# A change to a kernel

A Trainium2 kernel in raw Bass. Each change is traced through the code before it is run; then its result is given, and at the end why.

## The inputs

From the reference program:

~~~python
D_MODEL = 1024
BATCH = 1
SEQ = 256
DEPTH = 2
CHUNK = 64
Q_BLOCK = 128
EPS = 1e-6
N_MOD = 6
MLA_HEADS = 8
MLA_NOPE = 64
MLA_ROPE = 32
MLA_V = 64
Q_LORA = 256
KV_LORA = 128
ROPE_BASE = 10000.0
SB_HEADS = 8
SB_HEAD_DIM = 64
MLA_WIDTH = MLA_HEADS * MLA_V
SB_WIDTH = SB_HEADS * SB_HEAD_DIM
MIX_WIDTH = MLA_WIDTH + SB_WIDTH
IN_COLS = Q_LORA + KV_LORA + MLA_ROPE + 3 * SB_WIDTH
SPLIT_POINTS = (Q_LORA, Q_LORA + KV_LORA, Q_LORA + KV_LORA + MLA_ROPE,
                Q_LORA + KV_LORA + MLA_ROPE + SB_WIDTH,
                Q_LORA + KV_LORA + MLA_ROPE + 2 * SB_WIDTH)
D_FF = 2560
N_EXPERTS = 8
TOP_K = 2
D_FF_EXPERT = 3584
N_DENSE = (DEPTH + 1) // 2
N_MOE = DEPTH // 2
kernel_name = 'hymba_mla_stickbreaking_moe_adaln_chunk_causal'
_drawn_inputs = setup_inputs
def setup_inputs(seed: int = 0) -> dict:
    key = jax.random.key(seed)
    ks = jax.random.split(key, 24)
    f32 = jnp.float32
    def nrm(k, shape, scale):
        return jax.random.normal(k, shape, f32) * scale
    def gain(k, shape):
        return 1.0 + 0.1 * jax.random.normal(k, shape, f32)
    offset = jax.random.randint(ks[2], (BATCH, 1), 0, 64) * CHUNK
    positions = (offset + jnp.arange(SEQ, dtype=jnp.int32)[None, :]).astype(jnp.int32)
    return {
        'x': nrm(ks[0], (BATCH, SEQ, D_MODEL), 1.0),
        'c': nrm(ks[1], (BATCH, D_MODEL), 1.0),
        'positions': positions,
        'w_ada': nrm(ks[3], (DEPTH, D_MODEL, N_MOD * D_MODEL), 0.5 * D_MODEL ** -0.5),
        'b_ada': nrm(ks[4], (DEPTH, N_MOD * D_MODEL), 0.02),
        'g_mix': gain(ks[5], (DEPTH, D_MODEL)),
        'g_ffn': gain(ks[6], (DEPTH, D_MODEL)),
        'w_in': nrm(ks[7], (DEPTH, D_MODEL, IN_COLS), D_MODEL ** -0.5),
        'g_q_lat': gain(ks[8], (DEPTH, Q_LORA)),
        'w_uq': nrm(ks[9], (DEPTH, Q_LORA, MLA_HEADS * (MLA_NOPE + MLA_ROPE)), Q_LORA ** -0.5),
        'g_kv_lat': gain(ks[10], (DEPTH, KV_LORA)),
        'w_ukv': nrm(ks[11], (DEPTH, KV_LORA, MLA_HEADS * (MLA_NOPE + MLA_V)), KV_LORA ** -0.5),
        'g_grp_mla': gain(ks[12], (DEPTH, MLA_WIDTH)),
        'g_grp_sb': gain(ks[13], (DEPTH, SB_WIDTH)),
        'w_out': nrm(ks[14], (DEPTH, MIX_WIDTH, D_MODEL), MIX_WIDTH ** -0.5),
        'w_ff_gate': nrm(ks[15], (N_DENSE, D_MODEL, D_FF), D_MODEL ** -0.5),
        'w_ff_up': nrm(ks[16], (N_DENSE, D_MODEL, D_FF), D_MODEL ** -0.5),
        'w_ff_down': nrm(ks[17], (N_DENSE, D_FF, D_MODEL), D_FF ** -0.5),
        'w_router': nrm(ks[18], (N_MOE, D_MODEL, N_EXPERTS), D_MODEL ** -0.5),
        'b_router': nrm(ks[19], (N_MOE, N_EXPERTS), 0.01),
        'w_ex_gate': nrm(ks[20], (N_MOE, N_EXPERTS, D_MODEL, D_FF_EXPERT), D_MODEL ** -0.5),
        'w_ex_up': nrm(ks[21], (N_MOE, N_EXPERTS, D_MODEL, D_FF_EXPERT), D_MODEL ** -0.5),
        'w_ex_down': nrm(ks[22], (N_MOE, N_EXPERTS, D_FF_EXPERT, D_MODEL), D_FF_EXPERT ** -0.5),
        'g_final': gain(ks[23], (D_MODEL,)),
    }
def setup_inputs(seed=0):
    import zlib
    import numpy as np
    out = dict(_drawn_inputs(seed))
    spreads = {}
    factors = {'g_q_lat': 3.918, 'b_router': 7.861}
    for name, (base, spread) in spreads.items():
        noise = np.random.default_rng([zlib.crc32(name.encode()), seed]).standard_normal(out[name].shape)
        drawn = base * np.exp(spread * noise) if base else spread * noise
        out[name] = __import__('jax').numpy.asarray(drawn.astype(out[name].dtype))
    for name, factor in factors.items():
        out[name] = (out[name] * factor).astype(out[name].dtype)
    return out
~~~

## The kernel

This version passes the check below. Parts that the changes do not touch are left out, as marked.

~~~python
from contextlib import ExitStack
from itertools import islice
import numpy as np
import concourse.bass as bass
from concourse import mybir
ALU = mybir.AluOpType
ACT = mybir.ActivationFunctionType
AX = mybir.AxisListType
F32 = mybir.dt.float32
F32R = mybir.dt.float32r
I32 = mybir.dt.int32
U32 = mybir.dt.uint32
P = 128
EPS = 1e-6
CHUNK = 64
MASKED = -1e30
ROPE_BASE = 10000.0
EXP_LN = "natural_log_exp_and_others"
ABSENT = 4096.0
RAW = 7
SPLIT = 3
UNIT = 2048
TURN = (6.28125, float(np.float32(0.0019350051879882812)), float(2 * np.pi - 6.28125 - 0.0019350051879882812))
ROUND = 12582912.0
PI_IN = 3.1415925
def trunk_kernel(nc, x_in, c_in, positions, w_ada, b_ada, g_mix, g_ffn, w_in, g_q_lat, w_uq, g_kv_lat,
                 w_ukv, g_grp_mla, g_grp_sb, w_out, w_ff_gate, w_ff_up, w_ff_down, w_router, b_router,
                 w_ex_gate, w_ex_up, w_ex_down, g_final, out):
    L, D, _ = w_ada.shape
    T = x_in.shape[1]
    G = T // P
    KD = D // P
    QL, KVL = g_q_lat.shape[1], g_kv_lat.shape[1]
    MW, SW = g_grp_mla.shape[1], g_grp_sb.shape[1]
    HD = 64
    H = SW // HD
    QW = w_uq.shape[2] // H
    RO = QW - HD
    RH = RO // 2
    LAT = QL + KVL + RO
    FF = w_ff_gate.shape[2]
    E, FE = w_ex_gate.shape[1], w_ex_gate.shape[3]
    FC, EC = FF // 512, FE // 512
# ... lines 44 to 46 left out
    def end(name, use):
        ends[name] = sum(s[3] == use for s in stream)
    def k_rows(w, half, c0, n):
        return w[half * 512:(half + 1) * 512, c0:c0 + n].rearrange("(k p) n -> p k n", p=P)
    def add_ada(l, c, half):
        stream.append((k_rows(w_ada[l], half, c * 512, 512), 4, 512, "dve"))
    def add_cols(name, w, c0, n):
        for half in range(2):
            stream.append((k_rows(w, half, c0, n), 4, n, "split"))
        end(name, "split")
    def add_ff(kind, c, half):
        if kind == "down":
            r0 = c * 512 + half * 256
            stream.append((w_ff_down[0][r0:r0 + 256, :].rearrange("(k p) n -> p k n", p=P), 2, 1024, "split"))
        else:
            w = w_ff_gate if kind == "gate" else w_ff_up
            stream.append((k_rows(w[0], half, c * 512, 512), 4, 512, "split"))
        if half == 1:
            end((kind, c), "split")
    def ffn_order(chunks):
        o = []
        for c in range(chunks):
            o += [("gate", c, 0), ("gate", c, 1), ("up", c, 0), ("up", c, 1)]
            if c > 0:
                o += [("down", c - 1, 0), ("down", c - 1, 1)]
        return o + [("down", chunks - 1, 0), ("down", chunks - 1, 1)]
    order = ffn_order(EC)
    ff_order = ffn_order(FC)
    chunks = [(0, c) for c in range(12)] + [(1, c) for c in (0, 1, 2, 3, 6, 7, 8, 9, 4, 5, 10, 11)]
    IN_FF = range(10, 20)
    ada_units = [(l, c, half) for l, c in chunks for half in range(2)]
    FF_FIRST = 3
    ff_ada = {j: 1 for j in range(FF_FIRST, len(ff_order) - 1) if j % 4}
    ff_ada[FF_FIRST] = 2
    for u in ada_units[:8]:
        add_ada(*u)
    for l in range(L):
        ada = iter(ada_units[8:2 * IN_FF.start] if l == 0 else ada_units[2 * IN_FF.stop:])
        def add_next_ada(n):
            for u in islice(ada, n):
                add_ada(*u)
        def add_half(w, c0, n, half):
            stream.append((k_rows(w, half, c0, n), 4, n, "split"))
# ... lines 90 to 132 left out
    NU = len(order)
    at = {u: j for j, u in enumerate(order)}
    def sb_heads(i):
        return [i, i + 2, i + 4, i + 6] if i < 2 else [4 * ((i - 2) // 2) + (i - 2) % 2 + a for a in (0, 2)]
    assert NU % RAW == 0 and NU % SPLIT == 0
    with ExitStack() as ctx:
        def sb(name, shape, dt=F32, where=None):
            return (where or ctx).enter_context(nc.sbuf_tensor(name, shape, dt))
        def sem(name):
            return ctx.enter_context(nc.semaphore(name))
        bank = [ctx.enter_context(nc.psum_tensor(f"bank{i}", [P, 512], F32)) for i in range(8)]
# ... lines 144 to 159 left out
        before = sb("before", [P, P])
# ... lines 161 to 171 left out
        ring_sum = sb("ring_sum", [P, 2, 512])
# ... lines 173 to 207 left out
        ff_sum = sb("ff_sum", [P, len(IN_FF), 512], where=ffn)
# ... lines 209 to 281 left out
        ONE_LAYER = 3
        block = ctx.enter_context(nc.Block())
        def unit_view(n):
            _, k, cols, _ = stream[n]
            return raw[:, n % RAW, 0:k * cols].rearrange("p (k n) -> p k n", k=k)
        def unit_wait(eng, n):
            eng.wait_ge(unit_in[n % RAW], 16 * (n // RAW + 1))
        @block.sync
        def _(sp):
            def load(n):
                if n >= RAW:
                    old = n - RAW
                    sp.wait_ge({"split": lo_done, "pe": plain_used, "dve": vec_used}[stream[old][3]], split_at[old] + 1)
                sp.dma_start(unit_view(n), stream[n][0]).then_inc(unit_in[n % RAW], 16)
# ... lines 296 to 311 left out
            for n in range(2, N0):
# ... lines 313 to 315 left out
                if n == n_ff + 8:
                    sp.wait_ge(x_done, 4)
                    sp.dma_start(gate_m[:, :], bias(1, 2)).then_inc(bias_in, 16)
                if n == n_second + RAW + 1:
                    sp.wait_ge(x_done, 8)
                    sp.dma_start(gate_f[:, :], bias(1, 5)).then_inc(bias_in, 16)
                load(n)
            def load_expert(q, e):
                for j, (kind, c, half) in enumerate(order):
# ... lines 325 to 330 left out
                    else:
# ... lines 332 to 334 left out
                        dst = raw[:, slot, :].rearrange("p (k n) -> p k n", k=4)
                    sp.dma_start(dst, src).then_inc(unit_in[slot], 16)
            sp.dma_start(final_gain[:, :], g_final.rearrange("(o d) -> o d", o=1).to_broadcast([P, D])).then_inc(final_in, 16)
            sp.dma_start(wr[:, :, :], w_router[0].rearrange("(k p) e -> p k e", p=P)).then_inc(router_in, 16)
# ... lines 339 to 354 left out
        def _(pool):
# ... lines 356 to 376 left out
            pool.memset(chunked[0:CHUNK, P + CHUNK:2 * P], MASKED).then_inc(consts, 1)
            pool.wait_ge(x_done, 8 * L - 4)
            pool.memset(acc[:, :, :], 0.0).then_inc(acc_zero, 1)
        @block.scalar
        def _(act_e):
            own = [0]
            def link(ins):
                ins.then_inc(act_own, 1)
                own[0] += 1
                act_e.wait_ge(act_own, own[0])
            def hi(s):
                n = units_of["split"][s]
                words = stream[n][1] * stream[n][2]
                unit_wait(act_e, n)
                if s >= SPLIT:
                    act_e.wait_ge(split_used, s - SPLIT + 1)
                act_e.activation(w_hi[:, s % SPLIT, 0:words], raw[:, n % RAW, 0:words], ACT.Copy).then_inc(hi_done, 1)
            def rstd_of(m, n):
                act_e.wait_ge(var_done, m + 1)
                link(act_e.activation(rstd[:, 0:n], squares[:, 0:n], ACT.Ln))
                act_e.activation(rstd[:, 0:n], rstd[:, 0:n], ACT.Exp, scale=-0.5).then_inc(rstd_done, 1)
            def evacuate(m, dst, gain, shift):
                for k in range(KD):
                    if k % 2 == 0:
                        act_e.wait_ge(h_tp, 4 * m + k // 2 + 1)
                    src = bank[k // 2][:, (k % 2) * T:(k % 2 + 1) * T]
                    if shift is None:
                        act_e.activation(dst[:, k, :], src, ACT.Copy, scale=gain(k)).then_inc(hf_done, 1)
                    else:
                        act_e.activation(dst[:, k, :], src, ACT.Identity, bias=shift(k), scale=gain(k)).then_inc(hf_done, 1)
            act_e.wait_ge(small_in, 16 * 8)
            act_e.activation(rows2[0:8, :], rows2[0:8, :], ACT.Silu).then_inc(c_silu, 1)
            s = 0
            for l in range(L):
# ... lines 411 to 419 left out
                for g in range(G):
                    if l > 0:
                        act_e.wait_ge(x_done, 8 * l - 1 + g)
                    act_e.activation(y[:, g, :], x[:, g, :], ACT.Square, accum_out=squares[:, g:g + 1]).then_inc(sq_done, 1)
                rstd_of(4 * l, G)
                if l == 0:
                    hi(s); s += 1
                act_e.wait_ge(mod_done, 4 * l + 2)
                evacuate(m, hf, gcol(0), scol(0))
                for _ in range(3 if l == 0 else 2):
# ... lines 430 to 437 left out
                def out_of_psum(i):
                    act_e.wait_ge(split_used, ends["q" if i < 2 else "k", l])
                    dst = (q_sbt if i < 2 else k_sbt)[:, 2 * (i % 2):2 * (i % 2) + 2, :]
                    act_e.activation(dst, bank[4 + i][:, :].rearrange("p (a t) -> p a t", t=T), ACT.Copy,
                                     scale=HD ** -0.5 if i < 2 else 1.0).then_inc(qk_done, 1)
# ... lines 443 to 459 left out
                for b in range(3):
                    col = 8 + 2 * l + b if b < 2 else 12 + l
                    src = bank[0][:, b * T:(b + 1) * T] if b < 2 else bank[1][:, 0:T]
                    act_e.activation(lat_t[:, b, :], src, ACT.Copy, scale=cols2[:, col:col + 1]).then_inc(latt_done, 1)
                out_of_psum(0)
                out_of_psum(1)
# ... lines 466 to 525 left out
                for g in range(G):
                    act_e.wait_ge(x_done, 8 * l + 3 + g)
                    act_e.activation(y[:, g, :], x[:, g, :], ACT.Square, accum_out=squares[:, g:g + 1]).then_inc(sq_done, 1)
                rstd_of(4 * l + 3, G)
                act_e.wait_ge(mod_done, 4 * l + 4)
                evacuate(m + 2, hfn if l == 0 else hfm, gcol(1), scol(1))
                if l == 0:
# ... lines 533 to 544 left out
            def evacuate_rows(done):
                for i in range(2):
                    act_e.activation(ye_hi[:, i * 512:(i + 1) * 512], bank[4 + i][:, :], ACT.Copy).then_inc(done, 1)
            def evacuate_gathered(q, half):
                act_e.wait_ge(hg_ready, q * 2 + (half + 1))
                for k in range(4 * half, 4 * half + 4):
                    act_e.activation(hgf[:, k, :], bank[6 + k // 4][:, (k % 4) * P:(k % 4 + 1) * P], ACT.Identity,
                                     bias=mod[:, 1, 1, 0, k:k + 1], scale=mod[:, 1, 1, 1, k:k + 1]).then_inc(hgf_done, 1)
            def evacuate_selection(q):
                act_e.wait_ge(sw_tp, q + 1)
                act_e.activation(sel_t[:, :], bank[3][:, 0:T], ACT.Copy).then_inc(sw_done, 1)
            def expert(q):
                def hi_e(j):
                    act_e.wait_ge(unit_in[(N0 + j) % RAW], q * (16 * NU // RAW) + 16 * ((N0 + j) // RAW + 1))
                    act_e.wait_ge(split_used, q * NU + (S0 + j - SPLIT + 1))
                    act_e.activation(w_hi[:, (S0 + j) % SPLIT, :], raw[:, (N0 + j) % RAW, :], ACT.Copy).then_inc(hi_done, 1)
                def silu(c):
                    act_e.wait_ge(split_used, q * NU + (S0 + at["gate", c, 1] + 1))
                    act_e.activation(e_act[:, :], bank[0][:, :], ACT.Silu).then_inc(esilu, 1)
                def high_t(c):
                    act_e.wait_ge(e_tp, q * EC + (c + 1))
                    act_e.activation(e_hi[:, c % 2, :, :], bank[2][:, :].rearrange("p (k t) -> p k t", t=P),
                                     ACT.Copy).then_inc(ehi_done, 1)
# ... lines 568 to 600 left out
        def _(dve):
            own = [0]
            def link(ins):
                ins.then_inc(dve_own, 1)
                own[0] += 1
                dve.wait_ge(dve_own, own[0])
            def lo(s):
                n = units_of["split"][s]
                words = stream[n][1] * stream[n][2]
                dve.wait_ge(hi_done, s + 1)
                dve.tensor_tensor(w_lo[:, s % SPLIT, 0:words], raw[:, n % RAW, 0:words],
                                  w_hi[:, s % SPLIT, 0:words].bitcast(F32), ALU.subtract).then_inc(lo_done, 1)
            nsq = [0]
            def variance(cols):
                nsq[0] += cols[-1][1]
                dve.wait_ge(sq_done, nsq[0])
                for i, (a, b, w) in enumerate(cols):
                    ins = dve.tensor_scalar(squares[:, a:b], squares[:, a:b], 1.0 / w, EPS, ALU.mult, ALU.add)
                    if i + 1 < len(cols):
                        link(ins)
                ins.then_inc(var_done, 1)
            def split_operand(m, src):
                for j in range(4):
                    dve.wait_ge(hf_done, 8 * m + 2 * j + 2)
                    part = slice(2 * j, 2 * j + 2)
                    dve.tensor_copy(h_hi[:, part, :], src[:, part, :]).then_inc(h_done, 1)
                    dve.wait_ge(h_done, 8 * m + 2 * j + 1)
                    dve.tensor_tensor(h_lo[:, part, :], src[:, part, :], h_hi[:, part, :].bitcast(F32),
                                      ALU.subtract).then_inc(h_done, 1)
            def normalise(norm):
                dve.wait_ge(rstd_done, norm + 1)
                for g in range(G):
                    dve.tensor_scalar(y[:, g, :], x[:, g, :], rstd[:, g:g + 1], None, ALU.mult).then_inc(y_done, 1)
            def mod_shift(l, i, b, c0):
                p0 = l * 48 + 24 * i
                dve.tensor_tensor(mod[:, l, i, 0, :], bank[b][:, c0:c0 + KD], cols1[:, p0:p0 + KD], ALU.add).then_inc(mod_done, 1)
            def mod_gain(l, i, b, c0):
                p0 = l * 48 + 24 * i + KD
                gcol = 96 + 16 * i + 8 * l
                link(dve.tensor_tensor(modt[:, i, :], bank[b][:, c0:c0 + KD], cols1[:, p0:p0 + KD], ALU.add))
                dve.scalar_tensor_tensor(out=mod[:, l, i, 1, :], in0=modt[:, i, :], scalar=1.0,
                                         in1=cols1[:, gcol:gcol + KD], op0=ALU.add, op1=ALU.mult).then_inc(mod_done, 1)
            def gate_half(b, r, gate, half, bias, biases):
                dve.wait_ge(crossed, r + 1)
                dve.wait_ge(bias_in, 16 * biases)
                c = slice(half * 512, (half + 1) * 512)
                dve.tensor_tensor(gate[:, c], bias, bank[b][:, :], ALU.add).then_inc(gate_done, 1)
            vec = [0]
            def sum_unit():
                n = units_of["dve"][vec[0]]
                r, half = vec[0] // 2, vec[0] % 2
                vec[0] += 1
                w = unit_view(n)
                unit_wait(dve, n)
                if r not in IN_FF:
                    dst = ring_sum[:, r % 2, :]
                    if r >= 2 and half == 0:
                        dve.wait_ge(crossed, r - 1)
                else:
                    dst = ff_sum[:, r - IN_FF.start, :]
                for k in range(4):
                    ck = cols2[:, 4 * half + k:4 * half + k + 1]
                    if half == 0 and k == 0:
                        ins = dve.tensor_scalar(dst, w[:, k, :], ck, None, ALU.mult)
                    else:
                        ins = dve.scalar_tensor_tensor(out=dst, in0=w[:, k, :], scalar=ck, in1=dst, op0=ALU.mult, op1=ALU.add)
                    if k < 3:
                        link(ins)
                ins.then_inc(vec_used, 1)
                if half == 0:
                    dve.wait_ge(vec_used, vec[0])
            def add_gated(gate, used, ready, product, halves=(0, 1)):
                for c in halves:
                    for g in range(G):
                        i = 2 * c + g
                        if i in ready:
                            dve.wait_ge(quarter_done, ready[i])
                        else:
                            dve.wait_ge(split_used, used[c])
                        cs = slice(c * 512, (c + 1) * 512)
                        link(dve.tensor_tensor(product(i % 2), bank[4 + i][:, :], gate[:, cs], ALU.mult))
                        dve.tensor_tensor(x[:, g, cs], x[:, g, cs], product(i % 2), ALU.add).then_inc(x_done, 1)
            def rotation_angles():
                dve.wait_ge(pos_in, 16)
                dve.wait_ge(pool_own, 7 + RH)
                link(dve.tensor_copy(pos_f[:, :], pos_i[:, :]))
                for g in range(G):
                    link(dve.tensor_scalar(ang[:, g, :], freq[:, :], pos_f[:, g:g + 1], None, ALU.mult))
                link(dve.tensor_scalar(turns[:, 0, :, :], ang[:, :, :], 1.0 / (2 * np.pi), None, ALU.mult))
                link(dve.tensor_scalar(turns[:, 1, :, :], turns[:, 0, :, :], 0.25, None, ALU.add))
                link(dve.tensor_scalar(turns[:, :, :, :], turns[:, :, :, :], ROUND, None, ALU.add))
                link(dve.tensor_scalar(turns[:, :, :, :], turns[:, :, :, :], -ROUND, None, ALU.add))
                for i in range(2):
                    for j, part in enumerate(TURN):
                        src = ang[:, :, :] if j == 0 else rest[:, i, :, :]
                        link(dve.scalar_tensor_tensor(out=rest[:, i, :, :], in0=turns[:, i, :, :], scalar=-part, in1=src,
                                                      op0=ALU.mult, op1=ALU.add))
                link(dve.tensor_scalar(rest[:, 1, :, :], rest[:, 1, :, :], float(np.pi / 2), None, ALU.add))
                dve.tensor_scalar(rest[:, :, :, :], rest[:, :, :, :], PI_IN, -PI_IN, ALU.min, ALU.max).then_inc(angles, 1)
                dve.wait_ge(trig_done, 1)
                for i in range(2):
                    half = slice(i * RH, (i + 1) * RH)
                    dve.tensor_copy(cos2[:, :, 0, half], trig[:, 1, :, :]).then_inc(trig2, 1)
                    dve.tensor_scalar(sin2[:, :, 0, half], trig[:, 0, :, :], -1.0 if i == 0 else 1.0, None, ALU.mult).then_inc(trig2, 1)
# ... lines 705 to 715 left out
            for l in range(L):
                m = ONE_LAYER * l
                RM = 4 if l == 0 else IN_FF.stop
                if l == 0:
                    dve.wait_ge(crossed, 4)
                    mod_shift(0, 0, 4, 0)
                    mod_gain(0, 0, 4, KD)
                    lo(s); s += 1
                    split_operand(m, hf)
                    lo(s); s += 1
                    lo(s); s += 1
                    rotation_angles()
                else:
                    variance([(0, 2, D)])
                    normalise(4 * l)
                    dve.wait_ge(crossed, IN_FF.stop)
                    for i in range(2):
                        mod_shift(1, i, 2, 2 * KD * i)
                        mod_gain(1, i, 2, 2 * KD * i + KD)
                    split_operand(m, hf)
                    lo(s); s += 1
                for _ in range(2):
                    lo(s); s += 1
                    sum_unit()
                variance([(0, 2, QL), (2, 4, KVL)])
                dve.wait_ge(rstd_done, 4 * l + 2)
                if l == 0:
                    dve.wait_ge(trig2, 4)
                for g in range(G):
                    dve.tensor_scalar(lat[:, g, 0:QL], lat[:, g, 0:QL], rstd[:, g:g + 1], None, ALU.mult).then_inc(latn_done, 1)
                    dve.tensor_scalar(lat[:, g, QL:QL + KVL], lat[:, g, QL:QL + KVL], rstd[:, 2 + g:3 + g], None,
                                      ALU.mult).then_inc(latn_done, 1)
                lo(s); s += 1
                sum_unit()
                for g in range(G):
# ... lines 751 to 756 left out
                for g in range(G):
                    dve.tensor_copy(k_tok[:, g, :, HD:QW],
                                    lat[:, g, QL + KVL:LAT].rearrange("p (o c) -> p o c", o=1).to_broadcast([P, H, RO])
                                    ).then_inc(qkrot_done, 1)
                lo(s); s += 1
                sum_unit()
                gate_half(6, RM, gate_m, 0, gate_m[:, 0:512], 2 + l)
                gate_half(7, RM + 1, gate_m, 1, gate_m[:, 512:1024], 2 + l)
                lo(s); s += 1
                if l == 0:
                    sum_unit()
# ... lines 768 to 788 left out
                for i in range(1, 8, 2):
                    dve.wait_ge(qk_tp, 8 * l + i + 1)
                    dst = (q_t if i < 4 else k_t)[:, 2 * (i % 4):2 * (i % 4) + 2, :]
                    dve.tensor_copy(dst, bank[(4 + i) % 8][0:QW, :].rearrange("p (h t) -> p h t", t=T)).then_inc(qt_dve, 1)
                for i in range(6 + 2):
                    if 1 <= i <= 6:
# ... lines 795 to 823 left out
                        pr = probs[:, i % 2, :].rearrange("p (h k) -> p h k", k=w)
                        mk = chunked[:, T - w:T].rearrange("p (o k) -> p o k", o=1).to_broadcast([P, heads, w])
                        link(dve.tensor_tensor(pr, bank[4][:, :].rearrange("p (h k) -> p h k", k=w), mk, ALU.add))
                        dve.tensor_reduce(neg_max[:, c0:c0 + heads], pr, AX.X, ALU.max, negate=True).then_inc(max_done, 1)
                    if i == 3:
                        lo(s); s += 1
                    if i < 2 and l == 0:
                        sum_unit()
                    if i == 3 and l == 0:
                        dve.wait_ge(crossed, 8)
                        mod_shift(0, 1, 7, 0)
                    if 1 <= i <= 6:
                        j = i - 1
                        t = 6 * l + j
                        dve.wait_ge(p_tp, t + 1)
                        if j >= 2:
                            dve.wait_ge(mpv_done, t - 1)
                        dve.tensor_copy(probs_t[:, j % 2, :], bank[5][:, :]).then_inc(pt_done, 1)
                dve.wait_ge(p_done, 16 * (l + 1))
                link(dve.reciprocal(recip[:, :], sums[:, :]))
                dve.wait_ge(mpv_done, 6 * (l + 1))
# ... lines 845 to 859 left out
                sum_unit()
                sum_unit()
                lo(s); s += 1
                sum_unit()
                sum_unit()
                dve.wait_ge(gate_done, 2 if l == 0 else 6)
                for c in range(2):
                    add_gated(gate_m, (ends["out", l, 0], ends["out", l, 1]), {0: 5 * l + 1, 2: 5 * l + 2},
                              lambda i: probs[:, i, :], (c,))
                    if (l, c) == (0, 0):
                        dve.wait_ge(crossed, 10)
                        mod_gain(0, 1, 0, 0)
                if l == 1:
                    for half in range(2):
                        gate_half(half, RM + 2 + half, gate_f, half, gate_f[:, half * 512:(half + 1) * 512], 4)
                variance([(0, 2, D)])
                normalise(4 * l + 3)
                if l == 0:
                    lo(s); s += 1
                    split_operand(m + 2, hfn)
                    lo(s); s += 1
                    lo(s); s += 1
                    def gated_ff(c):
                        dve.wait_ge(silu_done, 2 * c + 2)
                        dve.wait_ge(split_used, ends["up", c])
                        for i in range(2):
                            link(dve.tensor_tensor(act[:, 2 * i:2 * i + 2, :], act[:, 2 * i:2 * i + 2, :],
                                                   bank[2 + i][:, :].rearrange("p (k t) -> p k t", t=T), ALU.mult))
                        if c >= 2:
                            dve.wait_ge(split_used, ends["down", c - 2])
                        dve.tensor_copy(a_hi[:, c % 2, :, :], act[:, :, :]).then_inc(a_done, 1)
                        dve.wait_ge(a_done, 2 * c + 1)
                        dve.tensor_tensor(a_lo[:, c % 2, :, :], act[:, :, :], a_hi[:, c % 2, :, :].bitcast(F32),
                                          ALU.subtract).then_inc(a_done, 1)
                    for j, (kind, c, half) in enumerate(ff_order):
                        if j >= FF_FIRST:
                            lo(s); s += 1
                        for _ in range(ff_ada.get(j, 0)):
                            sum_unit()
                        if (kind, c, half) == ("gate", 1, 1):
                            gated_ff(0)
                        if (kind, half) == ("down", 1) and c + 1 < FC:
                            gated_ff(c + 1)
                    for half in range(2):
                        gate_half(half, 10 + half, gate_f, half, gate_f[:, half * 512:(half + 1) * 512], 2)
                    lo(s); s += 1
                    lo(s); s += 1
                    dve.wait_ge(gate_done, 4)
                    add_gated(gate_f, (ends["down", FC - 1],) * 2, {0: 3, 1: 4, 2: 5},
                              lambda i: act[:, 2 * i:2 * i + 2, :].rearrange("p a t -> p (a t)"))
            dve.wait_ge(router_in, 32)
            dve.wait_ge(lgt_ready, 1)
            dve.tensor_copy(logits_t[:, :], bank[4][0:E, 0:T]).then_inc(lgt_done, 1)
            dve.wait_ge(lg_ready, 1)
            link(dve.tensor_tensor(logits[:, :, :], bank[6][:, 0:G * E].rearrange("p (g e) -> p g e", e=E),
                                   br[:, :].rearrange("p (o e) -> p o e", o=1).to_broadcast([P, G, E]), ALU.add))
# ... lines 916 to 949 left out
            def select(slot):
                for g in range(G):
                    dve.tensor_scalar(sel[:, g, :], slot_no[:, :], slot[:, g:g + 1], None, ALU.is_equal).then_inc(sel_done, 1)
            def low_rows(i, done):
                c = slice(i * 512, (i + 1) * 512)
                dve.tensor_tensor(ye_lo[:, c], bank[4 + i][:, :], ye_hi[:, c].bitcast(F32), ALU.subtract).then_inc(done, 1)
            def add_rows(i, done):
                g, half = i // 2, i % 2
                a = acc[:, g, half * 512:(half + 1) * 512]
                dve.scalar_tensor_tensor(out=a, in0=bank[6 + i % 2][:, :], scalar=w_before[:, g:g + 1], in1=a,
                                         op0=ALU.mult, op1=ALU.add).then_inc(done, 1)
            def split_gathered(q):
                for i in range(2):
                    dve.wait_ge(hgf_done, q * KD + (4 * i + 4))
                    part = slice(4 * i, 4 * i + 4)
                    dve.tensor_copy(hg_hi[:, part, :], hgf[:, part, :]).then_inc(hg_done, 1)
                    dve.wait_ge(hg_done, q * 4 + (2 * i + 1))
                    dve.tensor_tensor(hg_lo[:, part, :], hgf[:, part, :], hg_hi[:, part, :].bitcast(F32),
                                      ALU.subtract).then_inc(hg_done, 1)
# ... lines 969 to 981 left out
                def lo_e(j):
                    dve.wait_ge(hi_done, q * NU + (S0 + j + 1))
                    sl = (S0 + j) % SPLIT
                    dve.tensor_tensor(w_lo[:, sl, :], raw[:, (N0 + j) % RAW, :], w_hi[:, sl, :].bitcast(F32),
                                      ALU.subtract).then_inc(lo_done, 1)
                def gated(c):
                    dve.wait_ge(esilu, q * EC + (c + 1))
                    dve.wait_ge(split_used, q * NU + (S0 + at["up", c, 1] + 1))
                    dve.tensor_tensor(e_act[:, :], e_act[:, :], bank[1][:, :], ALU.mult).then_inc(ea_done, 1)
                def low_t(c):
                    dve.wait_ge(ehi_done, q * EC + (c + 1))
                    dve.tensor_tensor(e_lo[:, c % 2, :, :], bank[2][:, :].rearrange("p (k t) -> p k t", t=P),
                                      e_hi[:, c % 2, :, :].bitcast(F32), ALU.subtract).then_inc(elo_done, 1)
# ... lines 995 to 1054 left out
        def _(pe):
            mm = pe.matmul
            def product(o, lh, ll, rh, rl, first, last):
                mm(o, lh, rh, start=first, stop=False, skip_group_check=True)
                mm(o, lh, rl, start=False, stop=False, skip_group_check=True)
                return mm(o, ll, rh, start=False, stop=last, skip_group_check=True)
            plain = [0]
            def plain_unit():
                n = units_of["pe"][plain[0]]
                plain[0] += 1
                unit_wait(pe, n)
                return unit_view(n)
            def across(r, b, c0=None):
                pe.wait_ge(vec_used, 2 * r + 2)
                src = ff_sum[:, r - IN_FF.start, :] if r in IN_FF else ring_sum[:, r % 2, :]
                if c0 is None:
                    last = mm(bank[b][:, :], ones[:, :], src, start=True, stop=True)
                else:
                    for j in range(4):
                        last = mm(bank[b][:, c0 + j:c0 + j + 1], src[:, j * P:(j + 1) * P], ones[:, 0:1], start=True,
                                  stop=True, skip_group_check=True)
                last.then_inc(crossed, 1)
            s = [0]
            def split_unit():
                n = units_of["split"][s[0]]
                _, k, cols, _ = stream[n]
                sl = s[0] % SPLIT
                s[0] += 1
                pe.wait_ge(lo_done, s[0])
                f = lambda w: w[:, sl, 0:k * cols].rearrange("p (k n) -> p k n", k=k)
                return f(w_hi), f(w_lo)
            def transposes(m, ready):
                pe.wait_ge(y_done, ready)
                for j in range(4):
                    for a in range(2):
                        for g in range(G):
                            k = 2 * j + a
                            last = pe.transpose(bank[j][:, a * T + g * P:a * T + (g + 1) * P], y[:, g, k * P:(k + 1) * P],
                                                ident[:, :])
                    last.then_inc(h_tp, 1)
            def operand_slices(m, kk):
                if m is not None and kk % 2 == 0:
                    pe.wait_ge(h_done, 8 * m + kk + 2)
            def rows_product(banks, cols, m=None, by_group=False):
                for half in range(2):
                    wh, wl = split_unit()
                    for g in range(G):
                        for k in range(4):
                            kk = 4 * half + k
                            if g == 0:
                                operand_slices(m, kk)
                            last = product(bank[banks + g][:, 0:cols], h_hi[:, kk, g * P:(g + 1) * P],
                                           h_lo[:, kk, g * P:(g + 1) * P], wh[:, k, :], wl[:, k, :], kk == 0, kk == 7)
                        if by_group and (half, g) == (1, 0):
                            last.then_inc(quarter_done, 1)
                    last.then_inc(split_used, 1)
            def columns_half(b0, half, m=None):
                wh, wl = split_unit()
                for j in range(4):
                    for k in range(4):
                        kk = 4 * half + k
                        if j == 0:
                            operand_slices(m, kk)
                        o = bank[b0 + j // 2][:, (j % 2) * T:(j % 2 + 1) * T]
                        js = slice(j * P, (j + 1) * P)
                        last = product(o, wh[:, k, js], wl[:, k, js], h_hi[:, kk, :], h_lo[:, kk, :],
                                       kk == 0 and j % 2 == 0, kk == 7)
                last.then_inc(split_used, 1)
            def columns_product(b0, m=None):
                columns_half(b0, 0, m)
                columns_half(b0, 1, m)
# ... lines 1126 to 1130 left out
            pe.wait_ge(cols_done, 2)
            across(0, 4, 0)
            across(1, 4, 4)
            transposes(0, 2)
            across(2, 4, 8)
            across(3, 4, 12)
            normed = 0
            for l in range(L):
                m = ONE_LAYER * l
                RM = 4 if l == 0 else IN_FF.stop
                normed += 2
                if l > 0:
                    for n in range(8):
                        across(12 + n, 2, 4 * n)
                    pe.wait_ge(mod_done, 8)
                    transposes(m, normed)
                rows_product(0, LAT, m)
                rows_product(2, 512)
                columns_half(4, 0)
                across(RM, 6)
                pe.wait_ge(latn_done, 4 * (l + 1))
                pe.wait_ge(lat_done, 2 * (l + 1))
                for b in range(3):
                    for g in range(G):
                        o = bank[0][:, b * T + g * P:b * T + (g + 1) * P] if b < 2 else bank[1][:, g * P:(g + 1) * P]
                        last = pe.transpose(o, lat[:, g, b * P:(b + 1) * P], ident[:, :])
                    if b > 0:
                        last.then_inc(lat_tp, 1)
                columns_half(4, 1)
                uq = plain_unit()
                pe.wait_ge(latt_done, 3 * (l + 1))
                pe.wait_ge(vsb_done, 2 * (l + 1))
                for g in range(G):
                    bq = 2 if g == 0 else 0
                    for i, (a, w) in enumerate(((0, 5 * QW), (5 * QW, 3 * QW))):
                        for k in range(2):
                            last = mm(bank[bq + i][:, 0:w], lat_t[:, k, g * P:(g + 1) * P], uq[:, k, a:a + w],
                                      start=k == 0, stop=k == 1)
                last.then_inc(plain_used, 1)
                across(RM + 1, 7)
                pe.wait_ge(gate_done, 2 if l == 0 else 6)
                columns_half(6, 0)
# ... lines 1173 to 1181 left out
                for i in range(8):
# ... lines 1183 to 1192 left out
                    for a in range(2):
                        for g in range(G):
                            last = pe.transpose(bank[(4 + i) % 8][0:QW, a * T + g * P:a * T + (g + 1) * P],
                                                src[:, g, 2 * (i % 4) + a, :], ident[:, :])
                    last.then_inc(qk_tp, 1)
                pe.wait_ge(qt_act, 4 * (l + 1))
                pe.wait_ge(qt_dve, 4 * (l + 1))
                if l == 0:
                    across(6, 7, 0)
                for i in range(6 + 3):
                    t = 6 * l + i
                    if i < 6:
                        if i >= 1:
                            pe.wait_ge(zm_done, t)
                        for a, h in enumerate(sb_heads(i)):
                            pp = slice((h % 2) * HD, (h % 2 + 1) * HD)
                            kb, qs, w = (1, slice(P, T), P) if i < 2 else (0, slice(0, T), T)
# ... lines 1210 to 1213 left out
                            pe.wait_ge(max_done, t)
                        for a in range(4 if i < 2 else 2):
                            h = 4 * i + a if i < 2 else 2 * (i - 2) + a
                            g, w = (0, P) if i < 2 else (1, T)
                            last = mm(bank[4][:, a * w:(a + 1) * w], q_t[:, h, g * P:(g + 1) * P], k_t[:, h, 0:w],
                                      start=(a == 0), stop=True, skip_group_check=True)
                        last.then_inc(s_ready, 1)
                    if l == 0 and i == 3:
                        across(7, 7, 4)
                    if 1 <= i <= 6:
                        j = i - 1
                        t = 6 * l + j
                        pe.wait_ge(keep_done, t + 1)
                        if j >= 1:
                            pe.wait_ge(w_done, t)
                        kb = keep[:, j if j < 2 else 2 + j % 2, :]
                        last = mm(bank[1][:, :], from_here[:, :], kb, start=True, stop=j < 2, skip_group_check=True)
                        if j >= 2:
                            for a, h in enumerate(sb_heads(j)):
                                last = mm(bank[1][:, a * T + P:(a + 1) * T], ones[:, :],
                                          keep[:, h % 2, (h // 2) * P:(h // 2 + 1) * P], start=False, stop=a == 1,
# ... lines 1235 to 1238 left out
                            pe.wait_ge(pt_done, t)
                        for a in range(4):
                            last = pe.transpose(bank[5][:, a * P:(a + 1) * P], probs[:, j % 2, a * P:(a + 1) * P],
                                                ident[:, :])
                        last.then_inc(p_tp, 1)
                    if 2 <= i <= 7:
                        j = i - 2
                        t = 6 * l + j
                        pe.wait_ge(pt_done, t + 1)
                        if l == 0 and j == 2:
                            pe.wait_ge(mod_done, 3)
                        for a in range(4):
                            if j < 2:
                                h, g, kb = 4 * j + a, 0, 0
                            else:
                                h, g, kb = 2 * (j - 2) + a // 2, 1, a % 2
                            last = mm(bank[6 + g][:, h * HD:(h + 1) * HD], probs_t[:, j % 2, a * P:(a + 1) * P],
                                      v_mla[:, kb, h * HD:(h + 1) * HD], start=(h == 0 and kb == 0), stop=(kb == g),
                                      skip_group_check=True)
                        last.then_inc(mpv_done, 1)
                    if i >= 3:
                        j = i - 3
                        t = 6 * l + j
                        pe.wait_ge(stick_done, t + 1)
                        for a, h in enumerate(sb_heads(j)):
                            if j < 2:
                                last = mm(bank[3][:, h * HD:(h + 1) * HD], sticks[:, j % 2, a * P:(a + 1) * P],
                                          v_sb[:, 1, h * HD:(h + 1) * HD], start=(j == 0 and a == 0), stop=False,
                                          skip_group_check=True)
                            else:
                                for g in range(G):
                                    last = mm(bank[2 + g][:, h * HD:(h + 1) * HD],
                                              sticks[:, j % 2, a * T + g * P:a * T + (g + 1) * P],
                                              v_sb[:, 0, h * HD:(h + 1) * HD], start=(j == 2 and a == 0 and g == 0),
                                              stop=True, skip_group_check=True)
                        last.then_inc(pv_done, 1)
# ... lines 1275 to 1278 left out
                if l == 0:
                    across(8, 0, 0)
                    across(9, 0, 4)
                    pe.wait_ge(mod_done, 4)
                else:
                    across(RM + 2, 0)
# ... lines 1285 to 1318 left out
            pe.wait_ge(router_in, 32)
            pe.wait_ge(hf_done, KD * L * ONE_LAYER)
            for k in range(KD):
                last = mm(bank[4][0:E, 0:T], wr[:, k, :], hfm[:, k, :], start=k == 0, stop=k == KD - 1)
# ... lines 1323 to 1334 left out
            def gather(q):
                pe.wait_ge(sel_done, q * 2 + 2)
                for k in range(KD):
                    for g in range(G):
                        last = mm(bank[6 + k // 4][:, (k % 4) * P:(k % 4 + 1) * P], y[:, g, k * P:(k + 1) * P], sel[:, g, :],
                                  start=(k % 4 == 0 and g == 0), stop=g == 1, skip_group_check=True)
                    if k % 4 == 3:
                        last.then_inc(hg_ready, 1)
            def selection_t(q):
                for g in range(G):
                    last = pe.transpose(bank[3][:, g * P:(g + 1) * P], sel[:, g, :], ident[:, :])
                last.then_inc(sw_tp, 1)
            def scatter(i, done):
                g, half = i // 2, i % 2
                for part in (ye_hi, ye_lo):
                    last = mm(bank[6 + i % 2][:, :], sel_t[:, g * P:(g + 1) * P], part[:, half * 512:(half + 1) * 512],
                              start=part is ye_hi, stop=part is ye_lo, skip_group_check=True)
                last.then_inc(done, 1)
            gather(0)
            def expert(q):
                def unit(kind, c, half):
                    j = at[(kind, c, half)]
                    pe.wait_ge(lo_done, q * NU + (S0 + j + 1))
                    sl = (S0 + j) % SPLIT
                    k = 2 if kind == "down" else 4
                    f = lambda w: w[:, sl, :].rearrange("p (k n) -> p k n", k=k)
                    return f(w_hi), f(w_lo)
                def into(kind, c, b):
                    for half in range(2):
                        wh, wl = unit(kind, c, half)
                        if (kind, c) == ("gate", 0):
                            pe.wait_ge(hg_done, q * 4 + (2 * half + 2))
                        for k in range(4):
                            kk = 4 * half + k
                            last = product(bank[b][:, :], hg_hi[:, kk, :], hg_lo[:, kk, :], wh[:, k, :], wl[:, k, :],
                                           kk == 0, kk == 7)
                        last.then_inc(split_used, 1)
                def act_t(c):
                    pe.wait_ge(ea_done, q * EC + (c + 1))
                    if c > 0:
                        pe.wait_ge(elo_done, q * EC + c)
                    for a in range(4):
                        last = pe.transpose(bank[2][:, a * P:(a + 1) * P], e_act[:, a * P:(a + 1) * P], ident[:, :])
                    last.then_inc(e_tp, 1)
                def down(c, pair):
                    pe.wait_ge(elo_done, q * EC + (c + 1))
                    wh, wl = unit("down", c, pair)
                    for half in range(2):
                        for k in range(2):
                            kk = 2 * pair + k
                            cs = slice(half * 512, (half + 1) * 512)
                            last = product(bank[4 + half][:, :], e_hi[:, c % 2, kk, :], e_lo[:, c % 2, kk, :],
                                           wh[:, k, cs], wl[:, k, cs], c == 0 and kk == 0, c == EC - 1 and kk == 3)
                    last.then_inc(split_used, 1)
# ... lines 1389 to 1428 left out
_INS = ["x", "c", "positions", "w_ada", "b_ada", "g_mix", "g_ffn", "w_in", "g_q_lat", "w_uq", "g_kv_lat", "w_ukv",
        "g_grp_mla", "g_grp_sb", "w_out", "w_ff_gate", "w_ff_up", "w_ff_down", "w_router", "b_router", "w_ex_gate",
        "w_ex_up", "w_ex_down", "g_final"]
def kernel(**inputs):
# ... lines 1433 to 1436 left out
    for name in _INS:
        a = np.ascontiguousarray(inputs[name])
        arrays[f"in_{name}"] = a
        args.append(nc.dram_tensor(f"in_{name}", a.shape, mybir.dt.from_np(a.dtype), kind="ExternalInput").ap())
    shape = inputs["x"].shape
    out = nc.dram_tensor("out_trunk", shape, F32, kind="ExternalOutput").ap()
# ... lines 1443 to 1446 left out
~~~

## The check

Each version is built for the chip and then run in the instruction-level simulator with its race detector on. The run must end, and the outputs must be finite and agree with the reference within bounds. A version can fail by a data race, a semaphore race, a deadlock, NaN or inf, wrong values, a read of memory that it has not written, or a refusal by the build. The simulator fills memory that was never written with NaN and refuses most reads of bytes that still belong to an earlier tile.

## Change 1, to the kernel above

~~~diff
--- before.py
+++ after.py
@@ -76,6 +76,9 @@
     IN_FF = range(10, 20)
     ada_units = [(l, c, half) for l, c in chunks for half in range(2)]
     FF_FIRST = 3
+    cross_order = [*range(16), 20, 21, *range(16, 20), 22, 23]
+    crossed_at = {r: i + 1 for i, r in enumerate(cross_order)}
+    sum_before = {r: {20: 8, 21: 9}.get(r, r - 2) for r in range(24)}
     ff_ada = {j: 1 for j in range(FF_FIRST, len(ff_order) - 1) if j % 4}
     ff_ada[FF_FIRST] = 2
     for u in ada_units[:8]:
@@ -641,7 +644,7 @@
                 dve.scalar_tensor_tensor(out=mod[:, l, i, 1, :], in0=modt[:, i, :], scalar=1.0,
                                          in1=cols1[:, gcol:gcol + KD], op0=ALU.add, op1=ALU.mult).then_inc(mod_done, 1)
             def gate_half(b, r, gate, half, bias, biases):
-                dve.wait_ge(crossed, r + 1)
+                dve.wait_ge(crossed, crossed_at[r])
                 dve.wait_ge(bias_in, 16 * biases)
                 c = slice(half * 512, (half + 1) * 512)
                 dve.tensor_tensor(gate[:, c], bias, bank[b][:, :], ALU.add).then_inc(gate_done, 1)
@@ -655,7 +658,7 @@
                 if r not in IN_FF:
                     dst = ring_sum[:, r % 2, :]
                     if r >= 2 and half == 0:
-                        dve.wait_ge(crossed, r - 1)
+                        dve.wait_ge(crossed, crossed_at[sum_before[r]])
                 else:
                     dst = ff_sum[:, r - IN_FF.start, :]
                 for k in range(4):
@@ -726,12 +729,13 @@
                     lo(s); s += 1
                     rotation_angles()
                 else:
+                    lo(s); s += 1
                     variance([(0, 2, D)])
                     normalise(4 * l)
-                    dve.wait_ge(crossed, IN_FF.stop)
-                    for i in range(2):
-                        mod_shift(1, i, 2, 2 * KD * i)
-                        mod_gain(1, i, 2, 2 * KD * i + KD)
+                    dve.wait_ge(crossed, crossed_at[15])
+                    mod_shift(1, 0, 2, 0)
+                    mod_gain(1, 0, 2, KD)
+                    lo(s); s += 1
                     split_operand(m, hf)
                     lo(s); s += 1
                 for _ in range(2):
@@ -830,8 +834,12 @@
                     if i < 2 and l == 0:
                         sum_unit()
                     if i == 3 and l == 0:
-                        dve.wait_ge(crossed, 8)
+                        dve.wait_ge(crossed, crossed_at[7])
                         mod_shift(0, 1, 7, 0)
+                    if i == 3 and l == 1:
+                        dve.wait_ge(crossed, crossed_at[19])
+                        mod_shift(1, 1, 7, 0)
+                        mod_gain(1, 1, 7, KD)
                     if 1 <= i <= 6:
                         j = i - 1
                         t = 6 * l + j
@@ -866,9 +874,9 @@
                 for c in range(2):
                     add_gated(gate_m, (ends["out", l, 0], ends["out", l, 1]), {0: 5 * l + 1, 2: 5 * l + 2},
                               lambda i: probs[:, i, :], (c,))
-                    if (l, c) == (0, 0):
-                        dve.wait_ge(crossed, 10)
-                        mod_gain(0, 1, 0, 0)
+                if l == 0:
+                    dve.wait_ge(crossed, crossed_at[9])
+                    mod_gain(0, 1, 0, 0)
                 if l == 1:
                     for half in range(2):
                         gate_half(half, RM + 2 + half, gate_f, half, gate_f[:, half * 512:(half + 1) * 512], 4)
@@ -902,8 +910,6 @@
                             gated_ff(c + 1)
                     for half in range(2):
                         gate_half(half, 10 + half, gate_f, half, gate_f[:, half * 512:(half + 1) * 512], 2)
-                    lo(s); s += 1
-                    lo(s); s += 1
                     dve.wait_ge(gate_done, 4)
                     add_gated(gate_f, (ends["down", FC - 1],) * 2, {0: 3, 1: 4, 2: 5},
                               lambda i: act[:, 2 * i:2 * i + 2, :].rearrange("p a t -> p (a t)"))
@@ -1140,9 +1146,9 @@
                 RM = 4 if l == 0 else IN_FF.stop
                 normed += 2
                 if l > 0:
-                    for n in range(8):
+                    for n in range(4):
                         across(12 + n, 2, 4 * n)
-                    pe.wait_ge(mod_done, 8)
+                    pe.wait_ge(mod_done, 6)
                     transposes(m, normed)
                 rows_product(0, LAT, m)
                 rows_product(2, 512)
@@ -1220,6 +1226,10 @@
                         last.then_inc(s_ready, 1)
                     if l == 0 and i == 3:
                         across(7, 7, 4)
+                    if l == 1 and i < 3:
+                        across(16 + i, 7, 4 * i)
+                        if i == 2:
+                            across(19, 7, 12)
                     if 1 <= i <= 6:
                         j = i - 1
                         t = 6 * l + j
@@ -1245,8 +1255,8 @@
                         j = i - 2
                         t = 6 * l + j
                         pe.wait_ge(pt_done, t + 1)
-                        if l == 0 and j == 2:
-                            pe.wait_ge(mod_done, 3)
+                        if j == 2:
+                            pe.wait_ge(mod_done, 3 if l == 0 else 8)
                         for a in range(4):
                             if j < 2:
                                 h, g, kb = 4 * j + a, 0, 0
~~~

### Trace

1. Hunks in order.
   - New tables: `cross_order`, `crossed_at`, `sum_before`.
   - `gate_half` and `sum_unit` wait on `crossed` through these tables.
   - Layer 1 start on DVE: one `lo` before `variance`, the wait becomes `crossed_at[15]`, only `mod_*(1, 0, ...)` from bank 2, then another `lo`.
   - Head loop on DVE: at i == 3, l == 1, `mod_shift(1, 1, 7, 0)` and `mod_gain(1, 1, 7, KD)` read bank 7.
   - `mod_gain(0, 1, 0, 0)` moves after both `add_gated` halves.
   - Two `lo` leave the end of the layer 0 FFN.
   - PE: four `across` into bank 2 instead of eight, and `mod_done` 6.
   - PE head loop: `across(16..19)` into bank 7 at i = 0, 1, 2, 2.
   - PE at j == 2: `mod_done` 3 or 8.

2. Does `crossed` count the right product? PE issues 0..11 in layer 0, then 12..15 (count 16), `across(RM, 6)` with RM = 20 (17), 21 (18), 16, 17, 18, 19 (19 to 22), then 22 (23). The partner 23 lies in omitted lines. `cross_order` gives `crossed_at[15] = 16`, `[20] = 17`, `[21] = 18`, `[19] = 22`, `[22] = 23`, `[23] = 24`. These match. Matmuls on PE complete in program order, as the Trainium skill's TensorE page states, so one counter can name them.

3. Is `ring_sum` reused safely? For r = 2 the wait is `crossed_at[0] = 1`; for r = 9 it is `crossed_at[7] = 8`. For r = 20, slot 0 was last used by r = 8 because 10..19 go to `ff_sum`; the wait is 9. For r = 21 it is 10. For r = 22 the wait is 17, after product 20; for r = 23 it is 18. Each slot is free when written. The counter closes this one.

4. `mod_done` values: layer 0 gives 1, 2, 3, 4; layer 1 mixing gives 5, 6; layer 1 FFN gives 7, 8. ACT waits `4 * l + 2` = 6 before `evacuate(m, hf, ...)` and `4 * l + 4` = 8 before the later one. PE waits 6 before `transposes` overwrites bank 2. All agree.

5. Do the chunks match? In `chunks`, r = 12..15 are layer 1 columns 0..3, r = 16..19 are 6, 7, 8, 9, and 20, 21 are 4, 5. Four products of four columns fill bank 7 columns 0..15. `mod_shift` reads 0..7 and `mod_gain` 8..15 (KD = 8). Correct.

6. Is bank 7 free? `qk_tp` transpose i = 3 used it; PE waits `qt_dve` 4 * (l + 1) before the head loop. The next user is the `bank[6 + g]` product with g = 1 at j = 2, i = 4, now behind `mod_done` 8. At i = 2 and 3 the j = 0, 1 products go to bank 6. DVE reads bank 7 only after count 22. Each single-column `start=True` clears bits and not data. No bank collision appears.

7. Can the head loop lock? DVE at i = 3 waits for products issued on PE at i = 2. PE at i = 4 waits for `mod_done` 8, and its `pt_done` wait needs a copy that DVE issues later in the same i = 3 trip. PE at i = 2 needs nothing from DVE's i = 3 in the printed lines. Unit sums 16..19 were finished in the layer 0 FFN, so `vec_used` 40 is met.

8. Are the `lo` calls still complete? The FFN has three before the loop and one per j >= 3, which is `len(ff_order)`. The two removed belonged to layer 1's `w_in`. They now sit before `variance` and before `split_operand`, so PE's units keep their order. ACT runs two `hi` after the layer 1 evacuation against four early ones in layer 0, so two were evidently issued ahead of it in omitted lines; both moved `lo` then find them without needing `evacuate`. `load` of a reusing unit waits `lo_done`, later than before, but nothing `add_gated` needs depends on it.

9. Does moving `mod_gain(0, 1, 0, 0)` lock? PE does `across(8, 0, 0)`, `across(9, 0, 4)`, `pe.wait_ge(mod_done, 4)`. DVE now first needs both "out" halves. If PE issued the second half after that wait, both would hang. The products' lines are left out. The four lines before it have room for the transposes and both products, and `transposes` into bank 0 is the reason for the wait. This remains an open risk that no printed line decides.

10. Who owns the bytes of `ff_sum` at the new read? It is `sb("ff_sum", [P, len(IN_FF), 512], where=ffn)`: 10 * 512 * 4 = 20480 bytes, in a scoped stack, not in `ctx`. `across` at r = 16..19 reads slots 6..9, its last 8192 bytes. Before the change all eight reads ended before `pe.wait_ge(mod_done, 8)`, so before layer 1's mixing buffers such as `hf` and `lat` received data. Now they happen inside attention.

11. Can the mixing buffers be disjoint from `ffn`? The declarations are left out, so sizes come from use.
   - Common ones: `raw` 56 KiB, `w_hi` and `w_lo` 48, `x`, `y`, `h_hi`, `h_lo` 32, two gates 8, `ring_sum` 4: 148 KiB.
   - Attention: `q_t`, `k_t` 16, `v_mla`, `v_sb` 8, `q_sbt`, `k_sbt` 8, `probs`, `probs_t` 8, `keep` 8, `sticks` 4: 52 KiB.
   - Adding `ff_sum` gives 220 KiB, before `hf`, `lat`, token buffers, `act`, `a_hi` and `a_lo`. The SBUF page gives about 208 KiB usable.

   Something must therefore overlay. Separate names `hf`, `hfn`, `hfm`, and `probs` against `act` as the product scratch, point to mixing, FFN and MoE scopes sharing one region. An unusual split of `y` or `h_hi` could avoid it, which the printed lines do not exclude.

12. What would the overlap do? `across(16, 7, 0)` follows the i = 0 `s_ready`, after which DVE and ACT write attention temporaries (`probs`, `keep`, `sticks`) with no wait on `crossed`. The only new wait that covers these reads is DVE's count of 22 at i = 3. A temporary overlaying slots 6..9 and written in trip i = 0, as `probs` and `keep` are, is written unordered with the PE read: a data race. If only ordered buffers such as `q_t` overlay it, the sums are replaced by finite values and the layer 1 FFN modulation is wrong.

13. Weighing: the counters, bank 7 and `lo` orders hold. The riskiest access is the late read of `ff_sum` in the `ffn` scope, with no allocation change in the diff. The expected failure is an unordered overlap with attention scratch, then wrong values, then the hang of step 9. Hidden declarations keep this from being certain.

Verdict before the run: it fails with a data race (chance of passing: 30 in 100).

### Result

The version read memory that it had not written, or went out of bounds.

~~~text
RuntimeError: Attempt to read data for sbuf tensor ff_sum (id: 57) accessed memory that's potentially conflicting with
  - rot (line 143, 
~~~

## Trying a fix

Steps 10 to 12 found it: `ff_sum` (id 57) is read by `across(16 + i, 7, 4 * i)` inside layer 1's attention, when overlaid. The other owner is `rot`; line 143 is the `return` of `sb`, and the message is cut there. The reads must precede `transposes`.

~~~diff
--- before.py
+++ after.py
@@ -77,5 +77,5 @@
     ada_units = [(l, c, half) for l, c in chunks for half in range(2)]
     FF_FIRST = 3
-    cross_order = [*range(16), 20, 21, *range(16, 20), 22, 23]
+    cross_order = [*range(24)]
     crossed_at = {r: i + 1 for i, r in enumerate(cross_order)}
     sum_before = {r: {20: 8, 21: 9}.get(r, r - 2) for r in range(24)}
@@ -739,4 +739,7 @@
                     split_operand(m, hf)
                     lo(s); s += 1
+                    dve.wait_ge(crossed, crossed_at[19])
+                    mod_shift(1, 1, 7, 0)
+                    mod_gain(1, 1, 7, KD)
                 for _ in range(2):
                     lo(s); s += 1
@@ -837,8 +840,4 @@
                         dve.wait_ge(crossed, crossed_at[7])
                         mod_shift(0, 1, 7, 0)
-                    if i == 3 and l == 1:
-                        dve.wait_ge(crossed, crossed_at[19])
-                        mod_shift(1, 1, 7, 0)
-                        mod_gain(1, 1, 7, KD)
                     if 1 <= i <= 6:
                         j = i - 1
@@ -1149,4 +1148,7 @@
                     for n in range(4):
                         across(12 + n, 2, 4 * n)
+                    pe.wait_ge(y_done, normed)
+                    for n in range(4):
+                        across(16 + n, 7, 4 * n)
                     pe.wait_ge(mod_done, 6)
                     transposes(m, normed)
@@ -1174,4 +1176,6 @@
                                       start=k == 0, stop=k == 1)
                 last.then_inc(plain_used, 1)
+                if l > 0:
+                    pe.wait_ge(mod_done, 8)
                 across(RM + 1, 7)
                 pe.wait_ge(gate_done, 2 if l == 0 else 6)
@@ -1227,8 +1231,4 @@
                     if l == 0 and i == 3:
                         across(7, 7, 4)
-                    if l == 1 and i < 3:
-                        across(16 + i, 7, 4 * i)
-                        if i == 2:
-                            across(19, 7, 12)
                     if 1 <= i <= 6:
                         j = i - 1
~~~

All `ff_sum` reads now precede `transposes`, whose `h_tp` gates the writes of `hf`. The `y_done` wait frees bank 7 from the FFN product, and `mod_done` 8 keeps product 21 off it until DVE has read. `crossed` counts run in plain order, and no bytes are added. DVE's reads need only count 20, so no cycle appears. A left-out user of bank 7, or a left-out early writer over `ff_sum`, is the remaining risk, a small one. Chance of passing: 86 in 100.

The patched version passed the check.

The run confirms that the patched version passes; it was not run on a chip. The patch cures the fault. It gives up issuing products 16 to 19 inside the head loop, while DVE's reads stay off the path to `split_operand`. "The reads must precede `transposes`" is too strong: they must precede the writes over their bytes, and no printed line ties `hf` to them. No hunk was tested alone; `mod_done` 8 at `j == 2` is now redundant.

## Why change 1 failed

The deciding rule is the check's: most reads of bytes that have passed to another tensor are refused, ordered or not, and this matmul's read of `ff_sum` is one of them. `where=ffn` puts `ff_sum` in a scoped stack, so its bytes can be handed on outside the FFN.

Before the change, `pe.wait_ge(mod_done, 8)` stood before `transposes(m, normed)`, behind products 12 to 19, the eight layer 1 products that read `ff_sum`, which protected those reads from whatever waited on `h_tp`.

On a chip, where the new owner was really written over a slot, its data would be used as an adaLN sum and give wrong modulation (not run).

The trace in hindsight. Steps 10 and 11 found the cause. Step 12 went wrong on its kind: it put a race with `probs`, `keep` or `sticks` first, and expected buffers written in order to yield only finite wrong values. The check as printed "refuses most reads of bytes that still belong to an earlier tile", so ownership counts before values do. `across(16, 7, 0)` is the first moved read, and it comes after `pe.wait_ge(qt_dve, 4 * (l + 1))`, so the layer 1 tensors that feed the q/k transposes are written before it. The lines that declare and write `rot` are left out; that it is written on the way to those transposes is inferred from its name. An ordered overwrite is therefore met before any race with the scratch of the head loop.

Step 13 repeated this ranking. Step 9's possible hang is not a fault: the patched version leaves the moved `mod_gain(0, 1, 0, 0)` as it was, and passes. The sizes in step 11 (148, 52, 220 KiB) recount correctly.

To carry over. When a change moves a read of a scoped tensor past the start of the next phase, list the tensors that phase has already written by the new read. For most reads, an overlap with bytes that one of them has written in order is refused as a read of another tensor's bytes before any later race or wrong value appears. For a tensor that the phase writes later over the same bytes, the read must be ordered before that write.
